# A change to a kernel

A Trainium2 kernel in raw Bass. Each change is traced through the code before it is run; then its result is given, and at the end why.

## The inputs

From the reference program:

~~~python
D_MODEL = 1024
BATCH = 1
SEQ = 256
DEPTH = 2
D_RNN = D_MODEL
N_LRU_BLOCKS = 8
LRU_BLOCK = D_RNN // N_LRU_BLOCKS
CONV_WIDTH = 4
CONV_PAD_LEFT = 1
LRU_C = 8.0
HEAD_DIM = 64
HEADS_PER_GROUP = 4
WINDOWS = (128, 512, 2048)
DILATIONS = (1, 4, 16)
N_GROUPS = len(WINDOWS)
N_ATT_HEADS = N_GROUPS * HEADS_PER_GROUP
ATT_WIDTH = N_ATT_HEADS * HEAD_DIM
ATT_OUT = HEADS_PER_GROUP * HEAD_DIM
ROT_DIM = HEAD_DIM // 4
ROPE_THETA = 500000.0
BAND_BLOCK = 64
N_BRANCHES = 2
IN_WIDTH = 2 * D_RNN + 3 * ATT_WIDTH + N_BRANCHES * D_MODEL
D_FF = 2816
N_EXPERTS = 8
TOP_K = 2
D_EXPERT = 3584
N_DENSE = (DEPTH + 1) // 2
N_MOE = DEPTH // 2
RMS_EPS = 1e-6
kernel_name = "hybrid_rglru_dilated_attn_moe_encoder"
_drawn_inputs = setup_inputs
def setup_inputs(seed: int = 0) -> dict:
    key = jax.random.key(seed)
    ks = jax.random.split(key, 24)
    f32 = jnp.float32
    def nrm(k, shape, fan_in):
        return jax.random.normal(k, shape, f32) * (fan_in ** -0.5)
    u = jax.random.uniform(ks[10], (DEPTH, 2, D_RNN), f32, 0.9, 0.999)
    a0 = u ** (1.0 / LRU_C)
    lru_lambda = jnp.log(a0) - jnp.log1p(-a0)
    return {
        "x": jax.random.normal(ks[0], (BATCH, SEQ, D_MODEL), f32),
        "norm_mix_g": 1.0 + 0.02 * jax.random.normal(ks[1], (DEPTH, D_MODEL), f32),
        "w_in": nrm(ks[2], (DEPTH, D_MODEL, IN_WIDTH), D_MODEL),
        "conv_w": nrm(ks[3], (DEPTH, CONV_WIDTH, D_RNN), CONV_WIDTH),
        "conv_b": 0.02 * jax.random.normal(ks[4], (DEPTH, D_RNN), f32),
        "w_rgate": nrm(ks[5], (DEPTH, 2, N_LRU_BLOCKS, LRU_BLOCK, LRU_BLOCK), LRU_BLOCK),
        "b_rgate": 0.02 * jax.random.normal(ks[6], (DEPTH, 2, D_RNN), f32),
        "w_igate": nrm(ks[7], (DEPTH, 2, N_LRU_BLOCKS, LRU_BLOCK, LRU_BLOCK), LRU_BLOCK),
        "b_igate": 0.02 * jax.random.normal(ks[8], (DEPTH, 2, D_RNN), f32),
        "lru_lambda": lru_lambda,
        "w_proj_lru": nrm(ks[11], (DEPTH, D_RNN, D_MODEL), D_RNN),
        "w_proj_att": nrm(ks[12], (DEPTH, ATT_OUT, D_MODEL), ATT_OUT),
        "w_out": nrm(ks[13], (DEPTH, D_MODEL, D_MODEL), D_MODEL),
        "norm_ffn_g": 1.0 + 0.02 * jax.random.normal(ks[14], (DEPTH, D_MODEL), f32),
        "w_dense_gate": nrm(ks[15], (N_DENSE, D_MODEL, D_FF), D_MODEL),
        "w_dense_up": nrm(ks[16], (N_DENSE, D_MODEL, D_FF), D_MODEL),
        "w_dense_down": nrm(ks[17], (N_DENSE, D_FF, D_MODEL), D_FF),
        "w_router": nrm(ks[18], (N_MOE, D_MODEL, N_EXPERTS), D_MODEL),
        "w_exp_gate": nrm(ks[19], (N_MOE, N_EXPERTS, D_MODEL, D_EXPERT), D_MODEL),
        "w_exp_up": nrm(ks[20], (N_MOE, N_EXPERTS, D_MODEL, D_EXPERT), D_MODEL),
        "w_exp_down": nrm(ks[21], (N_MOE, N_EXPERTS, D_EXPERT, D_MODEL), D_EXPERT),
        "final_norm_g": 1.0 + 0.02 * jax.random.normal(ks[22], (D_MODEL,), f32),
    }
def setup_inputs(seed=0):
    import zlib
    import numpy as np
    out = dict(_drawn_inputs(seed))
    spreads = {}
    factors = {'b_rgate': 3.326, 'b_igate': 2.945, 'final_norm_g': 2.824}
    for name, (base, spread) in spreads.items():
        noise = np.random.default_rng([zlib.crc32(name.encode()), seed]).standard_normal(out[name].shape)
        drawn = base * np.exp(spread * noise) if base else spread * noise
        out[name] = __import__('jax').numpy.asarray(drawn.astype(out[name].dtype))
    for name, factor in factors.items():
        out[name] = (out[name] * factor).astype(out[name].dtype)
    return out
~~~

## The kernel

This version passes the check below. Parts that the changes do not touch are left out, as marked.

~~~python
from collections import deque
from contextlib import ExitStack
import numpy as np
import concourse.bass as bass
from concourse import mybir
F32 = mybir.dt.float32
F32R = mybir.dt.float32r
I32 = mybir.dt.int32
ALU = mybir.AluOpType
ACT = mybir.ActivationFunctionType
AX = mybir.AxisListType
P = 128
D = 1024
KT = D // P
T = 256
TB = T // P
DEPTH = 2
CB = 512
HEADS, SLOTS, GROUPS, DH = 12, 4, 3, 64
QK = 2 * HEADS * DH
VW = HEADS * DH
WINDOWS, DILATIONS = (128, 512, 2048), (1, 4, 16)
UNITS = TB * SLOTS
PAIRS = UNITS // 2
KEYS = T + 2 * P
RES = 4
F_DENSE, F_EXP, EXPERTS = 2816, 3584, 8
EPS = 1e-6
SCALE = DH ** -0.5
NEG = -1e30
PART = 2048
HALF = PART // 2
R = 6
H = 4
LAG = 3
MIXER = ([(("x", n), "n", i) for i in range(2) for n in range(2)]
         + [(("qkv", n), "n", i) for n in range(4) for i in range(2)] + [(("qkv", 4), "h", 0)]
         + [((w, n), "n", i) for w in ("y", "g1", "g0") for n in range(2) for i in range(2)]
         + [(("lru", 0), "n", i) for i in range(2)] + [(("att", 0), "w", 0)]
         + [(("lru", 1), "n", i) for i in range(2)]
         + [(("out", n), "n", i) for n in range(2) for i in range(2)])
DSTEPS = F_DENSE // CB
STRIP = 32
GROUPS_E = 3
CAP = STRIP * GROUPS_E
LANES = P // STRIP
UNITS_E = 2
LANE_W = F_EXP // (UNITS_E * LANES)
UNIT_W = LANES * LANE_W
UNIT_TILES = LANE_W // STRIP
UNIT_PARTS = 2 * KT
def dense_order():
    out = []
    for c in range(DSTEPS + 1):
        kind, parts = ("n", 2) if c < DSTEPS else ("h", 1)
        step = [((w, c), kind, i) for w in ("gate", "up") for i in range(parts)]
        out += sorted(step, key=lambda part: part[2]) if c == 0 else step
        if c:
            out += [(("down", c - 1, n), "n", 0) for n in range(2)]
    return out[:-1] + [(("down", DSTEPS, 0), "s", 0)] + out[-1:]
IN_ORDER = (((1, 0), (1, 1), (0, 0), (0, 1), (1, 2), (0, 2), (0, 3), (1, 3)),
            ((0, 0), (0, 1), (1, 0), (0, 2), (1, 1), (0, 3), (1, 2), (1, 3)))
GATE_PARTS = [2 * (order.index((0, KT // 2 - 1)) + 1) for order in IN_ORDER]
SIDE = LANE_W // 2
PAIRS_E = KT // 2
def expert_order():
    out = [("in", u, 2 * p + k, m) for u in range(UNITS_E) for m, p in IN_ORDER[u] for k in range(2)]
    return out + [("down", d) for d in range(UNITS_E * UNIT_TILES // 2)]
E_ORDER = expert_order()
E_PARTS = len(E_ORDER)
N_IN = E_ORDER.index(("down", 0))
N_DOWN = E_PARTS - N_IN
AT_COMBINE = [2, 2, 4, 4]
WHOLE = N_DOWN // 4 * 4
HID_TURNS = TB * (P // STRIP) ** 2
PUT_OFF = 3
E_TURNS = 4
TURNED_G = GROUPS_E * (P // STRIP)
SLOW = 2
SETS = 4
AHEAD = 4
SLOTS_E = 2 * PAIRS_E + N_DOWN
PAIR_AT = [E_ORDER.index(("in", 0, kt, 0)) for kt in range(0, KT, 2)]
DOWN_AT = [N_IN + d for d in range(N_DOWN)]
assert SLOTS_E % 2 == 0
ROW_ACT = 12
ROW_DVE = 6
BY_GROUP = (2, 0, 1)
def schedule():
    steps = []
    def norm_half(k, n):
        steps.extend([("xg", k, n), ("sq", k, n)])
    norm_half(0, 0)
    steps.append(("tn", 0, 0))
    norm_half(0, 1)
    for L in range(DEPTH):
        side = {}
        def at(gap, *what):
            side.setdefault(gap, []).extend(what)
        if L == 0:
            for i in range(4):
                at(1 + i / 2, ("rate", i))
        at(3, ("evac", ("x", 0)))
        at(4, ("tx", 0), ("evac", ("x", 1)), ("conv", 0))
        at(5, ("tx", 1), ("lg", 0, 0), ("conv", 1))
        at(6, ("evac", ("qkv", 0)), ("conv", 2), ("lg", 0, 1))
        at(7, ("conv", 3), ("lg", 0, 2))
        at(8, ("evac", ("qkv", 1)), ("lg", 0, 3))
        at(10, ("evac", ("qkv", 2)))
        for i, gap in enumerate((11, 11.5, 14)):
            at(gap, ("rope", i))
        at(12, ("evac", ("qkv", 3)), ("lg", 1, 0))
        at(13, ("evac", ("qkv", 4)), ("lg", 1, 1))
        at(14, ("lg", 1, 2))
        at(14.5, ("lg", 1, 3))
        at(15, ("evac", ("y", 0)))
        at(17, ("evac", ("y", 1)))
        for (d, hf), (tanh, decay, root, scan) in zip(
                ((0, 0), (0, 1), (1, 0), (1, 1)),
                ((8, 8.5, 9.5, 10), (10.5, 11, 12, 12.5), (13.5, 14, 15, 15.5), (16.5, 17, 17.5, 18))):
            at(tanh, ("la", d, hf))
            at(decay + (d == 1 and hf == 0) / 2, ("lx", d, hf))
            at(decay, ("le", d, hf))
            at(root, ("lb", d, hf))
            at(scan, ("ls", d, hf))
        at(16, ("ty", 0))
        at(18, ("ty", 1))
# ... lines 128 to 186 left out
                    steps.append(("evac", L, name))
                if name[0] == "down" and name[1] == DSTEPS:
                    norm_half(2, 0)
                elif j == len(order) - 1:
                    norm_half(2, 1)
                if ended and name == ("gate", DSTEPS):
                    steps.append(("th", L, DSTEPS - 1))
    return steps + [("rl", 0), ("tn", 2 * DEPTH - 1, 1), ("rl", 1), ("rs", 2 * DEPTH - 1)]
STEPS = schedule()
def tables():
    half_at, last_half, pair, freed, kinds = {}, {}, {}, {}, {}
    uses, ring = [0, 0, 0], {2: 0, 3: 1}
    todo = []
    for L in range(DEPTH):
        todo += [((L, n), k, i, 2) for n, k, i in MIXER]
        if L == 0:
            todo += [((L, n), k, i, 3) for n, k, i in dense_order()]
    for j, (key, kind, i, width) in enumerate(todo):
        half_at[key, i], last_half[key] = 2 * j, 2 * j + 2
        if key not in kinds:
            kinds[key] = kind
            pair[key], freed[key] = [], []
            for _ in range(2 if kind in "ws" else 1):
                if key[1][0] == "lru":
                    p = 2
                else:
                    p = ring[width] % width
                    ring[width] += 1
                pair[key].append(p)
                freed[key].append(uses[p])
                uses[p] += TB
    turn, n = {}, 0
    highs, h = {}, 0
    count = {"tn": 2, "tx": 2, "ty": 2, "tq": 1, "ap": 2, "av": 1, "tm": 2, "th": 2}
    for s in STEPS:
        if s[0] in count:
            turn[s] = n
            n += count[s[0]]
        if s[0] in ("tn", "av", "tm", "th", "tc"):
            h += count.get(s[0], 1)
            highs[s] = h
    return half_at, last_half, pair, freed, kinds, turn, n, 2 * len(todo), highs
HALF_AT, LAST_HALF, PAIR, FREED, KIND, TURN, N_TURN, N_HALF, HIGHS = tables()
STATIC_PARTS = N_HALF // 2
assert E_PARTS % SLOW == 0 and LANE_W % STRIP == 0 and UNIT_W <= PART
WIDE = R + H
RING = WIDE + 1
def wide_ring():
    loads = [(STATIC_PARTS + R - 1 - i) // R for i in range(R)] + [0] * (RING - R)
    place, value = [], []
    for m in range(EXPERTS * E_PARTS):
        p = (STATIC_PARTS + m) % R if m < R else m if m < RING else place[m - RING]
        loads[p] += 1
        place.append(p)
        value.append(16 * loads[p])
    return place, value, loads
PLACE, LANDED_AT, LOADS = wide_ring()
C_ID, C_IOTA, C_BEFORE, C_ONES = 0, P, 2 * P, 3 * P
C_MASK = 4 * P
C_COS = C_MASK + TB * KEYS
C_SIN = C_COS + TB * 8
C_LOW = C_SIN + TB * 8
C_END = C_LOW + EXPERTS * EXPERTS
V_CONVW = 0
V_CONVB = V_CONVW + DEPTH * 4 * KT
V_BR = V_CONVB + DEPTH * KT
V_BI = V_BR + DEPTH * 2 * KT
V_LAM = V_BI + DEPTH * 2 * KT
V_ROUTER = V_LAM + DEPTH * 2 * KT
V_END = V_ROUTER + KT * EXPERTS
def build(nc, stream, e_in, e_down, gates_w, x_in, norms, consts_in, vecs_in, out, tokens, table):
    with ExitStack() as ctx:
        def keep(name, shape, dt=F32, into=ctx):
            return into.enter_context(nc.sbuf_tensor(name, shape, dt))
        def sem(name):
            return ctx.enter_context(nc.semaphore(name))
        keep("front", [P, 480])
        with ExitStack() as m:
            wide = keep("wide", [P, WIDE, PART], into=m)
        raw = keep("raw", [P, R, PART])
        w_hi = keep("w_hi", [P, H, HALF], F32R)
        w_lo = keep("w_lo", [P, H, HALF], F32R)
        x = keep("x", [P, TB, D])
        with ExitStack() as m:
            sums_a = keep("sums_a", [P, SETS // 2, 4, CB], into=m)
        a_hi = keep("a_hi", [P, KT, T], F32R)
        a_lo = keep("a_lo", [P, KT, T], F32R)
        xn = keep("xn", [P, TB, D])
        gain = keep("gain", [P, D])
        const = keep("const", [P, C_END])
        vec = keep("vec", [P, V_END])
        NC = DEPTH * 2 * KT
        rate = keep("rate", [P, 3, NC])
        small = keep("small", [P, 64])
        keep("back", [P, 16])
        with ExitStack() as m:
            wg = keep("wg", [P, 2, 2, KT, P], into=m)
        with ExitStack() as m:
            sm = keep("sm", [P, 2, 2, KEYS], into=m)
            pt = [keep(f"pt{i}", [P, KEYS // P, P], into=m) for i in range(2)]
            att_hi = keep("att_hi", [P, 2, T], F32R, m)
            att_lo = keep("att_lo", [P, 2, T], F32R, m)
        with ExitStack() as m:
            picked = keep("picked", [P, 2 * TB, D], into=m)
        with ExitStack() as m:
            sums_w = keep("sums_w", [P, SETS // 2, 4, CB], into=m)
        keep("wg_place", [P, 4 * KT * P])
        arena = ExitStack()
        with arena:
            qk = keep("qk", [P, TB, QK], into=arena)
            v = keep("v", [P, TB, VW], into=arena)
            gy = keep("gy", [P, KT, T], into=arena)
            with ExitStack() as m:
                rg = keep("rg", [P, KT, T], into=m)
                ig = keep("ig", [P, KT, T], into=m)
                root = keep("root", [P, 4, T], into=m)
            with ExitStack() as m:
                qkT = keep("qkT", [P, HEADS // 2, 2, T], into=m)
                sg0 = keep("sg0", [P, TB, D], into=m)
            keep("u_place", [P, 2 * KT * T + 4 * T], into=arena)
            with ExitStack() as m:
                xT = keep("xT", [P, KT, T + 3], into=m)
                keep("xT_end", [P, 104], into=m)
                xc = keep("xc", [P, KT, T], into=m)
            with ExitStack() as m:
                lru_lo = keep("lru_lo", [P, KT, T], F32R, m)
                keep("gap", [P, 128], into=m)
                lru_hi = keep("lru_hi", [P, KT, T], F32R, m)
        with ExitStack() as m:
            hid = [keep(f"hid{i}", [P, TB, CB], into=m) for i in range(2)]
            hidT = keep("hidT", [P, 4, T], into=m)
            hT_hi = [keep(f"hT_hi{i}", [P, 4, T], F32R, m) for i in range(2)]
            hT_lo = [keep(f"hT_lo{i}", [P, 4, T], F32R, m) for i in range(2)]
        with ExitStack() as m:
            with ExitStack() as m2:
                extra = keep("extra", [P, PART], into=m2)
            xs = keep("xs", [P, TB, D], into=m)
            gTs = [keep(f"gT{i}", [P, KT, CAP], into=m) for i in range(2)]
            fetched = keep("fetched", [P, D], into=m)
            eh = [keep(f"eh{i}", [P, LANE_W], into=m) for i in range(GROUPS_E)]
            hT = keep("hT", [P, UNITS_E * UNIT_TILES, CAP], into=m)
            with ExitStack() as m2:
                spare = keep("spare", [P, 4, CB], into=m2)
            y_hi = keep("y_hi", [P, D], F32R, m)
            y_lo = keep("y_lo", [P, D], F32R, m)
            yt = keep("yt", [P, CB], into=m)
            y_end = keep("y_end", [P, CB], into=m)
            sel = keep("sel", [P, TB, CAP], into=m)
            selT = keep("selT", [P, T], F32R, m)
            index = keep("index", [P, 1], I32, m)
            keep("sel_end", [P, 63], into=m)
            rows = keep("rows", [P, T], into=m)
# ... lines 339 to 359 left out
        bank = [ctx.enter_context(nc.psum_tensor(f"bank{i}", [P, CB], F32)) for i in range(4)]
        mid = ctx.enter_context(nc.psum_tensor("mid", [P, 2, CB], F32))
        turn = [ctx.enter_context(nc.psum_tensor(f"turn{i}", [P, CB], F32)) for i in range(2)]
# ... lines 363 to 366 left out
        def acc(p, b):
            return mid[:, b, :] if p == 2 else bank[2 * p + b][:, :]
# ... lines 369 to 371 left out
        before = const[:, C_BEFORE:C_BEFORE + P]
# ... lines 373 to 397 left out
        s_wg = sem("gate_weights_landed")
        landed = [sem(f"part_landed{i}") for i in range(RING)]
        first_rows = sem("first_rows_of_last_sum")
        hi_ready = sem("hi_ready")
# ... lines 402 to 464 left out
        index_ready = sem("row_numbers_ready")
        stored = sem("tokens_stored")
        rows_landed = sem("expert_rows_landed")
        g_turned = sem("expert_rows_turned")
# ... lines 469 to 492 left out
        def product_done(eng, key):
            eng.wait_ge(used, LAST_HALF[key])
        def bank_full(eng, idx):
            eng.wait_ge(turned, idx + 1)
        def bank_read(eng, idx):
            eng.wait_ge(turn_free[idx % 2], idx // 2 + 1)
# ... lines 499 to 510 left out
        def split_lo(dve, h):
            part = h // 2
            lo = (h % 2) * HALF
            dve.wait_ge(hi_ready, h + 1)
            nc.vector.tensor_tensor(w_lo[:, h % H, :], raw[:, part % R, lo:lo + HALF],
                                    w_hi[:, h % H, :].bitcast(F32), ALU.subtract).then_inc(lo_ready, 1)
        def half_of(key, part):
            return HALF_AT[key, part]
        def scans_done(L, d, hf):
            return (L * 2 + d) * KT + 4 * (hf + 1)
        def evac_value(key, n=0):
            return FREED[key][n] + TB
        def evacuated(eng, key, n=0):
            eng.wait_ge(pair_free[PAIR[key][n]], evac_value(key, n))
        def mid_before(L, use):
            lru = min(use, 8)
            at_ = use - lru
            return L * (8 + PAIRS) + use, L * (8 * 4 + UNITS) + 4 * lru + 2 * at_
        def by_residue(a):
            return a.rearrange("p n (j r) -> p n r j", r=RES)
        def xslice(n):
            return slice(n * CB, (n + 1) * CB)
        gain_row, ones_row = qk[0:1, 0, 0:D], qk[0:1, 1, 0:P]
        def x_done(eng, k, n, b):
            L = (k - 1) // 2
            if k == 0:
                eng.wait_ge(s_x[n], 16)
                return
            if k % 2:
                key = (L, ("out", n))
            else:
                key = (L, ("down", DSTEPS, 0) if n == 0 else ("down", DSTEPS - 1, 1))
            eng.wait_ge(pair_free[PAIR[key][0]], FREED[key][0] + b + 1)
        U0 = N_HALF
        E_LAST = EXPERTS * E_PARTS
        ROUNDS = [0, EXPERTS, 2 * EXPERTS + 1]
        def each_expert(eng, pas):
            if pas == 0:
                for e in range(EXPERTS):
                    yield e
            else:
                with eng.Fori(0, EXPERTS) as e:
                    yield e
        FETCHES = [0, EXPERTS - 1, 2 * EXPERTS - 1]
        ENDS = ((0, 0, early[0]), (1, 0, early[1]), (0, 1, early[2]), (1, 1, late[0]))
        def column(e):
            return slice(e, e + 1) if type(e) is int else bass.ds(e, 1)
        def is_first(pas, e):
            return pas == 0 and type(e) is int and e == 0
        def is_last(pas, e):
            return pas == 0 and type(e) is int and e == EXPERTS - 1
        def outputs_from(pas):
            return (-EXPERTS, 1, EXPERTS + 2)[pas]
        def turns_from(pas):
            return E_TURNS * outputs_from(pas)
        def seven(pas, e):
            return pas == 0 and not is_last(pas, e)
        def gT_of(pas, e):
            return gTs[e % 2] if pas == 0 else gTs[0]
        def weights_of(pas, i, e):
            if pas:
                return raw[:, i % SLOW, :]
            if e or i >= R:
                return place_of(PLACE[e * E_PARTS + i])
            return raw[:, PLACE[i], :]
        def place_of(p):
            return extra[:, :] if p == WIDE else wide[:, p, :]
        def set_of(n):
            n = n % SETS
            return (sums_a, sums_w)[n // (SETS // 2)][:, n % (SETS // 2), :, :]
        def gate_sets(n):
            return [set_of(m)[:, j:j + 2, :].rearrange("p j f -> p (j f)")[:, 0:LANES * SIDE].rearrange(
                "p (r f) -> p r f", r=LANES) for m in (n, n + 1) for j in (0, 2)]
        def slot_of(e, i):
            what, *which = E_ORDER[i]
            if what == "down":
                return e * SLOTS_E + 2 * PAIRS_E + which[0]
            return e * SLOTS_E + which[1]
        def split(pas, e, u):
            return seven(pas, e) and u == 0
        gate_banks = (turn[0], turn[1], *early)
        down_banks = (turn[0], turn[1], early[2])
        def part_landed(eng, pas, i, e):
            if pas == 0:
                m = e * E_PARTS + i
                eng.wait_ge(landed[PLACE[m]], LANDED_AT[m])
            else:
                p = i % SLOW
                eng.wait_ge(landed[p], 16 * (LOADS[p] + (pas - 1) * E_LAST // SLOW + i // SLOW + 1)
                            + e * (16 * E_PARTS // SLOW))
        def expert_part(i, e):
            if E_ORDER[i][0] == "in":
                return e_in[e * N_IN + i, :, :], UNIT_W
            return e_down[e * N_DOWN + (i - N_IN), :, :], PART
        block = ctx.enter_context(nc.Block())
        @block.sync
        def _(sp):
            def load(slot_, part):
                sp.dma_start(raw[:, slot_, :], stream[part, :, :]).then_inc(landed[slot_], 16)
            def load_x(n):
                sp.dma_start(x[:, :, xslice(n)], x_in.rearrange("(b p) d -> p b d", p=P)[:, :, xslice(n)]
                             ).then_inc(s_x[n], 16)
            load_x(0)
            sp.dma_start(raw[:, 0, 0:HALF], stream[0, :, 0:HALF]).then_inc(first_landed, 16)
            sp.dma_start(raw[:, 0, HALF:PART], stream[0, :, HALF:PART]).then_inc(landed[0], 16)
            load_x(1)
            for i in range(1, R):
                load(i, i)
            with sp.Fori(1, STATIC_PARTS // R) as j:
                for i in range(R):
                    sp.wait_ge(lo_ready, 2 * R * j + 2 * (i + 1) - 2 * R)
                    load(i, j * R + i)
            for part in range(STATIC_PARTS // R * R, STATIC_PARTS):
                sp.wait_ge(lo_ready, 2 * (part - R + 1))
                load(part % R, part)
            def load_expert(place, slot_, i, e):
                source, w = expert_part(i, e)
                sp.dma_start(place[:, 0:w], source).then_inc(landed[slot_], 16)
            for m in range(R):
                sp.wait_ge(lo_ready, 2 * (STATIC_PARTS + m - R + 1))
                load_expert(raw[:, PLACE[m], :], PLACE[m], m, 0)
            def expert_loads(u0):
                with sp.Fori(0, EXPERTS - 1) as e:
                    for i in range(E_PARTS):
                        sp.wait_ge(used, u0 + i + 1 + e * E_PARTS)
                        if i + SLOW < E_PARTS:
                            load_expert(raw[:, i % SLOW, :], i % SLOW, i + SLOW, e)
                        else:
                            load_expert(raw[:, i % SLOW, :], i % SLOW, i + SLOW - E_PARTS, e + 1)
                for i in range(E_PARTS - SLOW):
                    sp.wait_ge(used, u0 + E_LAST - E_PARTS + i + 1)
                    load_expert(raw[:, i % SLOW, :], i % SLOW, i + SLOW, EXPERTS - 1)
            for m in range(R, E_LAST):
                if m == WIDE:
                    sp.wait_ge(stored, 16)
                    sp.wait_ge(g_full, 2)
                else:
                    sp.wait_ge(used, U0 if m < WIDE else U0 + m - RING + 1)
                load_expert(place_of(PLACE[m]), PLACE[m], m % E_PARTS, m // E_PARTS)
            sp.wait_ge(route_ready, 1)
            n = sp.value_load(most_i[0:1, 0:1], min_val=0, max_val=T)
            with sp.If(n > CAP):
                sp.wait_ge(used, U0 + E_LAST)
                sp.dma_start(xs[:, :, :], tokens.rearrange("(b p) d -> p b d", p=P)).then_inc(xs_back, 16)
                for pas in (1, 2):
                    for i in range(SLOW):
                        sp.wait_ge(used, U0 + pas * E_LAST)
                        load_expert(raw[:, i, :], i, i, 0)
                    expert_loads(U0 + pas * E_LAST)
            for i, (b, n) in enumerate(((0, 0), (0, 1), (1, 0))):
                sp.wait_ge(done, i + 1)
                sp.dma_start(out[b * P:(b + 1) * P, xslice(n)], xn[:, b, xslice(n)]).then_inc(out_sem, 16)
            sp.wait_ge(out_sem, 16 * 2 * TB)
        @block.gpsimd
        def _(pool):
            def load_gain(k):
                pool.dma_start(gain[:, :], norms[k:k + 1, :].to_broadcast([P, D])).then_inc(s_gain, 16)
            pool.wait_ge(landed[R - 1], 16)
            pool.dma_start(wg[:, :, :, :, :].rearrange("p a b n d -> p (a b n d)"),
                           gates_w[0, :, :]).then_inc(s_wg, 16)
            pool.dma_start(const[:, P:C_END], consts_in[:, P:C_END]).then_inc(s_const, 16)
            for s in STEPS:
                if s[0] == "xg" and s[2] == 1:
                    pool.wait_ge(xn_ready, 2 * TB * (s[1] + 1))
                    load_gain(s[1] + 1)
                elif s == ("evac", 0, ("out", 0)):
                    product_done(pool, (0, ("att", 0)))
                    pool.dma_start(wg[:, :, :, :, :].rearrange("p a b n d -> p (a b n d)"),
                                   gates_w[1, :, :]).then_inc(s_wg, 16)
            pool.wait_ge(ms_ready, 2 * DEPTH)
            nc.gpsimd.memset(slot[:, :, :], -1.0).then_inc(blank, 1)
            nc.gpsimd.memset(share[:, :, :], 0.0).then_inc(blank, 1)
            nc.gpsimd.memset(selT[:, :].bitcast(F32), 0.0).then_inc(selT_ready, 1)
            for n in range(2):
                nc.gpsimd.memset(spare[:, 2 * n:2 * n + 2, :], 0.0).then_inc(selT_ready, 1)
            pool.wait_ge(s_gain, 16 * 2 * DEPTH)
            pool.wait_ge(xs_ready, 2 * TB)
            pool.dma_start(tokens.rearrange("(b p) d -> p b d", p=P), xs[:, :, :]).then_inc(stored, 16)
            nc.gpsimd.memset(y_rows[:, :], 0.0).then_inc(row_blank, 1)
            pool.wait_ge(row_blank, 1)
            pool.dma_start(table[0:1, :], y_rows[0:1, :]).then_inc(row_stored, 16)
            pool.wait_ge(stored, 16)
            def fetch(n, e):
                pool.wait_ge(index_ready, n + 1 + e)
                nc.gpsimd.indirect_dma_start(fetched[0:CAP, :], None, tokens,
                                             bass.IndirectOffsetOnAxis(ap=index[0:CAP, 0:1], axis=0)).then_inc(rows_landed, 16)
# ... lines 697 to 711 left out
            def times_gain(pas):
                for n_ in range(2):
                    pool.wait_ge(summed, 4 * (outputs_from(pas) + EXPERTS) + 2 * n_ + 2)
                    nc.gpsimd.tensor_tensor(picked[:, 0, xslice(n_)], x[:, 1, xslice(n_)], gain[:, xslice(n_)],
                                            ALU.mult).then_inc(gained, 1)
# ... lines 717 to 733 left out
            def turn_high(dst, src, idx):
                bank_full(act, idx)
                nc.scalar.activation(dst, src, ACT.Copy).then_inc(turn_hi, 1)
                hi[0] += 1
            ahead = [0]
            def split_half():
                if ahead[0] < N_HALF:
                    split_hi(act, ahead[0])
                ahead[0] += 1
            def square(k, n, b, place, ready=sq_sum):
                if n == 0 and b == 0 and k:
                    act.wait_ge(ms_ready, k)
                nc.scalar.activation(place, x[:, b, xslice(n)], ACT.Square,
                                     accum_out=ss[:, n, b:b + 1]).then_inc(ready, 1)
            def deviation(k):
                act.wait_ge(ms_ready, k + 1)
                nc.scalar.activation(sd, ms, ACT.Sqrt).then_inc(sd_ready, 1)
# ... lines 751 to 956 left out
                    def piece(dst, src):
                        nc.scalar.activation(dst, src, ACT.Copy).then_inc(row_act, 1)
# ... lines 959 to 999 left out
            def last_deviation(b):
                act.wait_ge(ms_ready, 2 * DEPTH + b + 1)
                nc.scalar.activation(sd[:, b:b + 1], ms[:, b:b + 1], ACT.Sqrt).then_inc(sd_ready, 1)
            def last_quarter():
                act.wait_ge(gained, 2)
                act.wait_ge(rstd_ready, 2 * DEPTH + 2)
                nc.scalar.activation(xn[:, 1, xslice(1)], picked[:, 0, xslice(1)], ACT.Copy,
                                     scale=rstd[:, 1:2]).then_inc(last_done, 1)
                act.wait_ge(last_done, 1)
                act.dma_start(out[P:2 * P, xslice(1)], xn[:, 1, xslice(1)]).then_inc(out_sem, 16)
# ... lines 1010 to 1040 left out
            def turn_bank(idx):
                if idx >= 2:
                    pe.wait_ge(turn_free[idx % 2], idx // 2)
                return turn[idx % 2]
# ... lines 1045 to 1086 left out
            def stay_busy(times):
                key = (DEPTH - 1, ("out", 0))
                evacuated(pe, key)
                for _ in range(times):
                    nc.tensor.matmul(acc(PAIR[key][0], 1)[:, 0:2 * P], ident, const[:, 0:2 * P],
                                     start=True, stop=True)
# ... lines 1093 to 1271 left out
            def gather(j):
                for k in range(4):
                    kt = 4 * j + k
                    for b in range(TB):
                        ins = nc.tensor.matmul(late[1 + j][:, k * CAP:(k + 1) * CAP], xs[:, b, kt * P:(kt + 1) * P],
                                               sel[:, b, :], start=b == 0, stop=b == TB - 1)
                ins.then_inc(g_full, 1)
            def combine(i):
                b, n = i // 2, i % 2
                rows = selT[:, b * P:(b + 1) * P]
                nc.tensor.matmul(turn[i % 2][:, :], rows, y_hi[:, xslice(n)], start=True, stop=False)
                nc.tensor.matmul(turn[i % 2][:, :], rows, y_lo[:, xslice(n)], start=False,
                                 stop=True).then_inc(e_turned, 1)
            def strip(s_):
                return slice(STRIP * s_, STRIP * (s_ + 1))
# ... lines 1287 to 1289 left out
                def outputs_ready(e):
                    pe.wait_ge(y_act, 4 * (y0 + 1) + e * 4)
                    pe.wait_ge(y_dve, 3 * (y0 + 1) + e * 3)
# ... lines 1293 to 1332 left out
                                def four(place, h_, moving, opens=True, closes=True):
                                    for r in range(LANES):
                                        ins = nc.tensor.matmul(place[strip(r), :], h_, moving[:, r, :],
                                                               start=opens and kt < 2, stop=closes and kt >= KT - 2)
                                    return ins
# ... lines 1338 to 1392 left out
                                def term(bank_, lane, h_, b_, from_=0, to=N_DOWN - 1):
                                    return nc.tensor.matmul(bank_[strip(lane), :], h_, b_, start=d == from_, stop=d == to)
# ... lines 1395 to 1460 left out
        def _(dve):
            links = [0]
            hi = [0]
            def link(ins):
                ins.then_inc(chain, 1)
                links[0] += 1
                dve.wait_ge(chain, links[0])
            def turn_low(dst, dst_hi, src, idx):
                hi[0] += 1
                dve.wait_ge(turn_hi, hi[0])
                nc.vector.tensor_tensor(dst, src, dst_hi.bitcast(F32),
                                        ALU.subtract).then_inc(turn_free[idx % 2], 1)
# ... lines 1473 to 1480 left out
            def rates(stage):
                r0, r1, r2 = rate[:, 0, :], rate[:, 1, :], rate[:, 2, :]
                TERMS = 9
# ... lines 1484 to 1509 left out
            def split_half():
                if ahead[0] < N_HALF:
                    split_lo(dve, ahead[0])
                ahead[0] += 1
            last_sum = {}
            nc.vector.memset(ones_row, 1.0).then_inc(ones_ready, 1)
            for s in STEPS:
# ... lines 1517 to 1664 left out
                elif kind == "rope":
                    _, L, i = s
                    z = qk[:, :, :].rearrange("p b (h w) -> p b h w", w=DH)
                    NH = QK // DH
# ... lines 1669 to 1672 left out
                    W = TB * NH * 8
# ... lines 1674 to 1830 left out
            def select(col):
                for b in range(TB):
                    nc.vector.tensor_scalar(sel[:, b, :], iota[:, 0:CAP], slot[:, b, col], None,
                                            ALU.is_equal).then_inc(sel_ready, 1)
# ... lines 1835 to 1848 left out
            def add_output(n, b, half, place, col):
                dve.wait_ge(e_turned, n)
                xs_ = x[:, b, xslice(half)]
                nc.vector.scalar_tensor_tensor(out=xs_, in0=place, scalar=share[:, b, col],
                                               in1=xs_, op0=ALU.mult, op1=ALU.add).then_inc(summed, 1)
            def experts(pas):
# ... lines 1855 to 1867 left out
                def step(ins, n):
                    ins.then_inc(pick_s, 1)
                    dve.wait_ge(pick_s, n)
                def find_picks():
                    ok, val, hit, sh = (code[:, i, :, :] for i in range(4))
                    first, rest, s_first, s_rest = (pick[:, i, :] for i in range(4))
                    ranks_ = slot[:, :, 1:EXPERTS]
                    for e in range(EXPERTS - 1):
                        ins = nc.vector.tensor_scalar(val[:, :, e:e + 1], ranks_[:, :, e:e + 1], 1.0 + e * CAP, None,
                                                      ALU.add)
                        ins.then_inc(pick_s, 1)
                    step(nc.vector.tensor_scalar(ok, ranks_, float(CAP), None, ALU.is_lt), EXPERTS)
                    step(nc.vector.tensor_tensor(ok, ok, mask[:, :, 0:EXPERTS - 1], ALU.mult), EXPERTS + 1)
                    step(nc.vector.tensor_tensor(val, val, ok, ALU.mult), EXPERTS + 2)
                    step(nc.vector.tensor_tensor(sh, share[:, :, 1:EXPERTS], ok, ALU.mult), EXPERTS + 3)
                    step(nc.vector.tensor_reduce(first, val, AX.X, ALU.max), EXPERTS + 4)
                    step(nc.vector.tensor_reduce(rest, val, AX.X, ALU.add), EXPERTS + 5)
                    step(nc.vector.tensor_tensor(rest, rest, first, ALU.subtract), EXPERTS + 6)
                    for b in range(TB):
                        step(nc.vector.tensor_scalar(hit[:, b, :], val[:, b, :], first[:, b:b + 1], None,
                                                     ALU.is_equal), EXPERTS + 7 + b)
                    step(nc.vector.tensor_tensor(hit, hit, sh, ALU.mult), EXPERTS + 9)
                    step(nc.vector.tensor_reduce(s_first, hit, AX.X, ALU.add), EXPERTS + 10)
                    step(nc.vector.tensor_reduce(s_rest, sh, AX.X, ALU.add), EXPERTS + 11)
                    step(nc.vector.tensor_tensor(s_rest, s_rest, s_first, ALU.subtract), EXPERTS + 12)
                    for k in range(2):
                        nc.vector.tensor_copy(pick_i[:, k, :], pick[:, k, :]).then_inc(pick_ready, TB)
# ... lines 1895 to 1923 left out
                def hidden_sums(e, u):
                    dve.wait_ge(hT_turned, GROUPS_E * (q0 + u + 1 + e * UNITS_E))
                    half = UNIT_TILES // 2
                    strip_sums(hT[:, u * UNIT_TILES:(u + 1) * UNIT_TILES, :].rearrange("p (d c) t -> p d c t", c=2),
                               [sT[:, j, u * half:(u + 1) * half, :] for j in range(4)],
                               h_sums, 4 * (q0 + u + e * UNITS_E))
                def gathered_sums(e):
                    if e == 0:
                        dve.wait_ge(g_ready, 2)
                    else:
                        dve.wait_ge(g_turned, TURNED_G * e)
                        dve.wait_ge(w_sums_used, (e - 1) * SLOTS_E + 2 * PAIRS_E)
                    strip_sums(gT_of(pas, e)[:, :, :].rearrange("p (d c) t -> p d c t", c=2),
                               [gS[:, j, :, :] for j in range(4)], x_sums, 4 * e)
                def combine_gate(e):
                    k = e
                    g0, g1, g2, g3, _ = gate_banks
                    p1, p5, b_, c_ = (part_sum[:, j, :] for j in range(4))
                    low, high = eh[0], eh[1]
                    def pair(a):
                        return a.rearrange("p (n c) -> p n c", n=2)
                    def twice(a):
                        return a.rearrange("p (o c) -> p o c", o=1).to_broadcast([P, 2, SIDE])
                    dve.wait_ge(gate_copied, 2 * (k + 1))
                    if k:
                        dve.wait_ge(hT_turned, GROUPS_E * UNITS_E * k)
                    nc.vector.tensor_tensor(pair(low[:, :]), pair(g0[:, 0:LANE_W]), twice(p1), ALU.add).then_inc(gate_sums, 1)
                    nc.vector.tensor_tensor(c_, g2[:, SIDE:LANE_W], p5, ALU.add).then_inc(gate_sums, 1)
                    dve.wait_ge(gate_sums, 5 * k + 1)
                    nc.vector.tensor_tensor(b_, g3[:, 0:SIDE], low[:, SIDE:LANE_W], ALU.add).then_inc(gate_sums, 1)
                    dve.wait_ge(gate_sums, 5 * k + 2)
                    nc.vector.tensor_tensor(low[:, SIDE:LANE_W], low[:, SIDE:LANE_W], c_, ALU.add).then_inc(gate_sums, 1)
                    dve.wait_ge(gate_sums, 5 * k + 3)
                    nc.vector.tensor_tensor(pair(high[:, :]), pair(g1[:, 0:LANE_W]), twice(b_), ALU.add).then_inc(gate_sums, 1)
                def gating(e, u):
                    done_ = GROUPS_E * (q0 + u)
                    step_e = GROUPS_E * UNITS_E
                    dve.wait_ge(used, U0 + pas * E_LAST + (u + 1) * UNIT_PARTS + e * E_PARTS)
                    for n_, t_ in enumerate(BY_GROUP):
                        dve.wait_ge(e_silu, done_ + n_ + 1 + e * step_e)
                        nc.vector.tensor_tensor(eh[t_][:, :], late[t_][:, 0:LANE_W], eh[t_][:, :],
                                                ALU.mult).then_inc(e_hid, 1)
                    for n_, t_ in enumerate(BY_GROUP):
                        dve.wait_ge(e_hid, done_ + n_ + 1 + e * step_e)
                        nc.vector.transpose(
                            hT[:, u * UNIT_TILES:(u + 1) * UNIT_TILES, STRIP * t_:STRIP * (t_ + 1)],
                            eh[t_][:, :].rearrange("p (k f) -> p k f", f=STRIP)).then_inc(hT_turned, 1)
                def weight_sums(e, parts):
                    def first_sums(i):
                        n = slot_of(e, i)
                        if E_ORDER[i][0] == "in":
                            t1, t3, _, _ = gate_sets(n)
                            if n >= SETS:
                                dve.wait_ge(w_sums_used, n - SETS + 2)
                            upper, lower_ = (weights_of(pas, i + j, e)[:, 0:UNIT_W].rearrange("p (r f) -> p r f", r=LANES)
                                             for j in range(2))
                            part_landed(dve, pas, i, e)
                            nc.vector.tensor_tensor(t1, upper[:, :, SIDE:LANE_W], upper[:, :, 0:SIDE],
                                                    ALU.subtract).then_inc(w_first, 1)
                            part_landed(dve, pas, i + 1, e)
                            nc.vector.tensor_tensor(t3, lower_[:, :, SIDE:LANE_W], upper[:, :, SIDE:LANE_W],
                                                    ALU.subtract).then_inc(w_first, 1)
                        else:
                            blocks = weights_of(pas, i, e).rearrange("p (c n f) -> p c n f", c=2, n=2)
                            part_landed(dve, pas, i, e)
                            if n >= SETS:
                                dve.wait_ge(w_sums_used, n - SETS + 1)
                            nc.vector.tensor_tensor(set_of(n)[:, 0:2, :], blocks[:, :, 1, :], blocks[:, 0, :, :],
                                                    ALU.subtract).then_inc(w_first, 1)
                    def third_sum(i):
                        n = slot_of(e, i)
                        w_ = weights_of(pas, i, e)
                        if E_ORDER[i][0] == "in":
                            _, t3, t2, _ = gate_sets(n)
                            dve.wait_ge(w_first, n + 2)
                            nc.vector.tensor_tensor(t2, t3, w_[:, 0:UNIT_W].rearrange("p (r f) -> p r f", r=LANES)[:, :, 0:SIDE],
                                                    ALU.add).then_inc(w_second, 2)
                        else:
                            dve.wait_ge(w_first, n + 1)
                            nc.vector.tensor_tensor(set_of(n)[:, 2, :], set_of(n)[:, 1, :], w_[:, 0:CB],
                                                    ALU.add).then_inc(w_second, 1)
                    def last_sum(i):
                        n = slot_of(e, i)
                        if E_ORDER[i][0] == "in":
                            _, _, t2, t4 = gate_sets(n)
                            own_ = weights_of(pas, i + 1, e)[:, 0:UNIT_W].rearrange("p (r f) -> p r f", r=LANES)
                            dve.wait_ge(w_second, n + 2)
                            nc.vector.tensor_tensor(t4, own_[:, :, 0:SIDE], t2, ALU.subtract).then_inc(w_sums, 2)
                        else:
                            dve.wait_ge(w_second, n + 1)
                            nc.vector.tensor_tensor(set_of(n)[:, 3, :], weights_of(pas, i, e)[:, 2 * CB:3 * CB],
                                                    set_of(n)[:, 2, :], ALU.subtract).then_inc(w_sums, 1)
                    for at_, i in enumerate(parts):
                        first_sums(i)
                        if at_:
                            last_sum(parts[at_ - 1])
                        third_sum(i)
                    last_sum(parts[-1])
                def turn_selection(n, e):
# ... lines 2023 to 2034 left out
                for e in each_expert(dve, pas):
                    if is_last(pas, e):
                        most_reg.append(dve.value_load(most_i[0:1, 0:1], min_val=0, max_val=T))
                    if is_first(pas, e):
                        weight_sums(e, PAIR_AT[0:1])
                        gathered_sums(e)
                    if pas == 0 and e:
# ... lines 2042 to 2051 left out
                        dve.wait_ge(row_act, before_a + 5)
                        nc.vector.tensor_tensor(yt[0:2 * STRIP, :], b0[0:2 * STRIP, :], yt[0:2 * STRIP, :],
                                                ALU.add).then_inc(row_dve, 1)
                        if seven(pas, e):
                            weight_sums(e, PAIR_AT[0:1])
                        dve.wait_ge(row_act, before_a + 10)
                        nc.vector.tensor_tensor(high_0[0:CAP, :], high_0[0:CAP, :], low_0[0:CAP, :],
                                                ALU.add).then_inc(row_dve, 1)
                        dve.wait_ge(row_stored, 16 * e)
                        dve.wait_ge(row_act, before_a + 11)
                        dve.wait_ge(row_dve, before_d + 3)
                        nc.vector.tensor_tensor(y_rows[0:CAP, xslice(0)], yt[0:CAP, :], low_1[0:CAP, :],
                                                ALU.add).then_inc(row_dve, 1)
                        dve.wait_ge(row_act, before_a + 12)
                        dve.wait_ge(row_dve, before_d + 4)
                        nc.vector.tensor_tensor(y_rows[0:CAP, xslice(1)], high_0[0:CAP, :], high_1[0:CAP, :],
                                                ALU.add).then_inc(row_dve, 1)
                    elif pas:
                        output(e)
                        for m in range(4):
                            add_output(t0 + m + 1 + e * E_TURNS, m // 2, m % 2, turn[m % 2][:, :],
                                       column(e))
                    if seven(pas, e):
                        for at_ in range(1, 2 if e == 0 else PAIRS_E):
                            weight_sums(e, PAIR_AT[at_:at_ + 1])
                    dve.wait_ge(rows_turned, TURNED_G * (c0 + 1) + e * TURNED_G)
                    dve.wait_ge(selT_ready, 3)
                    nc.vector.tensor_copy(selT[0:CAP, :], rows[0:CAP, :]).then_inc(selT_ready, 1)
                    if not is_last(pas, e):
                        dve.wait_ge(g_full, 2 * (pas + 1))
                        select(column(e + 2))
                        dve.wait_ge(selT_ready, pas * EXPERTS + 4 + e)
                        turn_selection(c0 + 2, e)
                        dve.wait_ge(rows_turned, TURNED_G * (c0 + 2) + e * TURNED_G)
                        nc.vector.tensor_tensor(weighed[0:CAP, :], rows[0:CAP, :], number[0:CAP, :],
                                                ALU.mult).then_inc(index_s, 1)
                        dve.wait_ge(index_s, 2 * FETCHES[pas] + 1 + e * 2)
                        nc.vector.tensor_reduce(row_sum[0:CAP, :], weighed[0:CAP, :], AX.X,
                                                ALU.add).then_inc(index_s, 1)
                        dve.wait_ge(index_s, 2 * FETCHES[pas] + 2 + e * 2)
                        nc.vector.tensor_scalar(index[0:CAP, :], row_sum[0:CAP, :], -1.0, 0.0, ALU.add,
                                                ALU.max).then_inc(index_ready, 1)
                    if is_first(pas, e):
                        find_picks()
                    if seven(pas, e):
                        if e == 0:
                            weight_sums(e, PAIR_AT[2:4])
                        combine_gate(e)
                        gating(e, 0)
                        hidden_sums(e, 0)
                        turn_fetched(e)
                        if seven(pas, e + 1):
                            gathered_sums(e + 1)
                        weight_sums(e, DOWN_AT[0:AHEAD])
                        gating(e, 1)
                        weight_sums(e, DOWN_AT[AHEAD:N_DOWN // 2])
                        hidden_sums(e, 1)
                        weight_sums(e, DOWN_AT[N_DOWN // 2:])
                    else:
                        for u in range(UNITS_E):
                            if is_last(pas, e) and u == UNITS_E - 1:
                                add_picked()
                            gating(e, u)
                    if pas and not is_last(pas, e):
                        dve.wait_ge(used, U0 + pas * E_LAST + N_IN + e * E_PARTS)
                        turn_fetched(e)
            def ends(pas):
                y0, te = outputs_from(pas), turns_from(pas) + EXPERTS * E_TURNS
                last = slice(EXPERTS, EXPERTS + 1)
                dve.wait_ge(picked_added, 2 * TB)
                if pas == 0:
                    dve.wait_ge(rows_done, 1)
                else:
                    dve.wait_ge(used, U0 + (pas + 1) * E_LAST)
                nc.vector.tensor_copy(y_end[0:CAP, :], turn[0][0:CAP, :]).then_inc(y_dve, 1)
                dve.wait_ge(used, U0 + (pas + 1) * E_LAST)
                dve.wait_ge(y_act, 4 * (y0 + EXPERTS) + 4)
                half = yt[0:2 * STRIP, :]
                nc.vector.tensor_tensor(half, turn[1][0:2 * STRIP, :], half, ALU.add).then_inc(y_dve, 2)
                for i in range(4):
                    add_output(te + i + 1, *ENDS[i], last)
                if pas:
                    dve.wait_ge(final_sum, 4 * (pas + 1))
            def last_norm():
                dve.wait_ge(s_gain, 16 * 2 * DEPTH)
                def mean(b):
                    one = slice(b, b + 1)
                    dve.wait_ge(final_sum, TB + 1 + b)
                    link(nc.vector.tensor_tensor(ms[:, one], ss[:, 0, one], ss[:, 1, one], ALU.add))
                    nc.vector.tensor_scalar(ms[:, one], ms[:, one], 1.0 / D, EPS, ALU.mult, ALU.add).then_inc(ms_ready, 1)
                def inverse(b):
                    one = slice(b, b + 1)
                    dve.wait_ge(sd_ready, 2 * DEPTH + b + 1)
                    nc.vector.reciprocal(rstd[:, one], sd[:, one]).then_inc(rstd_ready, 1)
                    dve.wait_ge(rstd_ready, 2 * DEPTH + b + 1)
                def scaled(b, n):
                    nc.vector.scalar_tensor_tensor(
                        out=xn[:, b, xslice(n)], in0=x[:, b, xslice(n)], scalar=rstd[:, b:b + 1],
                        in1=gain[:, xslice(n)], op0=ALU.mult, op1=ALU.mult).then_inc(done, 1)
# ... lines 2151 to 2175 left out
def pack_cols(w, kt, cols):
    return w.reshape(kt, P, cols).transpose(1, 0, 2)
def part_of(w, kind, i):
    if kind == "s":
        return pack_cols(w, 2, D).reshape(P, 2, 2, CB).transpose(0, 2, 1, 3).reshape(P, PART)
    kt = {"n": 4, "h": 8, "w": 2}[kind]
    return pack_cols(w[i * kt * P:(i + 1) * kt * P], kt, w.shape[1]).reshape(P, PART)
def weight_stream(inp):
    out = np.empty((STATIC_PARTS, P, PART), np.float32)
    n = 0
    def put(*part):
        nonlocal n
        out[n] = part_of(*part)
        n += 1
# ... lines 2190 to 2223 left out
def expert_weights(inp):
# ... lines 2225 to 2229 left out
    return (np.ascontiguousarray(both).reshape(EXPERTS * N_IN, P, UNIT_W),
            np.ascontiguousarray(down).reshape(EXPERTS * N_DOWN, P, PART))
def token_order():
    return np.arange(T).reshape(T // RES, RES).transpose().reshape(T)
# ... lines 2234 to 2256 left out
def by_channel(a):
    a = a.reshape(a.shape[:-1] + (a.shape[-1] // P, P))
    return np.moveaxis(a, -1, 0).reshape(P, -1)
def kernel(**inputs):
# ... lines 2261 to 2277 left out
    aps = [nc.dram_tensor(f"in_{k}", a.shape, mybir.dt.from_np(a.dtype), kind="ExternalInput").ap()
           for k, a in arrays.items()]
    out = nc.dram_tensor("out_x", (T, D), F32, kind="ExternalOutput").ap()
    tokens = nc.dram_tensor("tokens", (T, D), F32, kind="Internal").ap()
    table = nc.dram_tensor("table", (1 + (EXPERTS - 1) * CAP, D), F32, kind="Internal").ap()
# ... lines 2283 to 2286 left out
~~~

## The check

Each version is built for the chip and then run in the instruction-level simulator with its race detector on. The run must end, and the outputs must be finite and agree with the reference within bounds. A version can fail by a data race, a semaphore race, a deadlock, NaN or inf, wrong values, a read of memory that it has not written, or a refusal by the build. The simulator fills memory that was never written with NaN and refuses most reads of bytes that still belong to an earlier tile.

## Change 1, to the kernel above

~~~diff
--- before.py
+++ after.py
@@ -77,8 +77,8 @@
 E_TURNS = 4
 TURNED_G = GROUPS_E * (P // STRIP)
 SLOW = 2
-SETS = 4
-AHEAD = 4
+SETS = 3
+AHEAD = 3
 SLOTS_E = 2 * PAIRS_E + N_DOWN
 PAIR_AT = [E_ORDER.index(("in", 0, kt, 0)) for kt in range(0, KT, 2)]
 DOWN_AT = [N_IN + d for d in range(N_DOWN)]
@@ -230,7 +230,7 @@
 STATIC_PARTS = N_HALF // 2
 assert E_PARTS % SLOW == 0 and LANE_W % STRIP == 0 and UNIT_W <= PART
 WIDE = R + H
-RING = WIDE + 1
+RING = WIDE + 2
 def wide_ring():
     loads = [(STATIC_PARTS + R - 1 - i) // R for i in range(R)] + [0] * (RING - R)
     place, value = [], []
@@ -268,7 +268,8 @@
         w_lo = keep("w_lo", [P, H, HALF], F32R)
         x = keep("x", [P, TB, D])
         with ExitStack() as m:
-            sums_a = keep("sums_a", [P, SETS // 2, 4, CB], into=m)
+            sums_a = keep("sums_a", [P, 4, CB], into=m)
+            extra_a = keep("extra_a", [P, PART], into=m)
         a_hi = keep("a_hi", [P, KT, T], F32R)
         a_lo = keep("a_lo", [P, KT, T], F32R)
         xn = keep("xn", [P, TB, D])
@@ -289,7 +290,7 @@
         with ExitStack() as m:
             picked = keep("picked", [P, 2 * TB, D], into=m)
         with ExitStack() as m:
-            sums_w = keep("sums_w", [P, SETS // 2, 4, CB], into=m)
+            sums_w = keep("sums_w", [P, SETS - 1, 4, CB], into=m)
         keep("wg_place", [P, 4 * KT * P])
         arena = ExitStack()
         with arena:
@@ -574,10 +575,10 @@
                 return place_of(PLACE[e * E_PARTS + i])
             return raw[:, PLACE[i], :]
         def place_of(p):
-            return extra[:, :] if p == WIDE else wide[:, p, :]
+            return wide[:, p, :] if p < WIDE else (extra, extra_a)[p - WIDE][:, :]
         def set_of(n):
             n = n % SETS
-            return (sums_a, sums_w)[n // (SETS // 2)][:, n % (SETS // 2), :, :]
+            return sums_w[:, n - 1, :, :] if n else sums_a[:, :, :]
         def gate_sets(n):
             return [set_of(m)[:, j:j + 2, :].rearrange("p j f -> p (j f)")[:, 0:LANES * SIDE].rearrange(
                 "p (r f) -> p r f", r=LANES) for m in (n, n + 1) for j in (0, 2)]
@@ -641,8 +642,9 @@
                     sp.wait_ge(used, u0 + E_LAST - E_PARTS + i + 1)
                     load_expert(raw[:, i % SLOW, :], i % SLOW, i + SLOW, EXPERTS - 1)
             for m in range(R, E_LAST):
-                if m == WIDE:
-                    sp.wait_ge(stored, 16)
+                if WIDE <= m < RING:
+                    if m == WIDE:
+                        sp.wait_ge(stored, 16)
                     sp.wait_ge(g_full, 2)
                 else:
                     sp.wait_ge(used, U0 if m < WIDE else U0 + m - RING + 1)
@@ -1973,7 +1975,7 @@
                         n = slot_of(e, i)
                         if E_ORDER[i][0] == "in":
                             t1, t3, _, _ = gate_sets(n)
-                            if n >= SETS:
+                            if n + 2 > SETS:
                                 dve.wait_ge(w_sums_used, n - SETS + 2)
                             upper, lower_ = (weights_of(pas, i + j, e)[:, 0:UNIT_W].rearrange("p (r f) -> p r f", r=LANES)
                                              for j in range(2))
~~~

### Trace

**Step 1. The hunks.**
- `SETS` and `AHEAD` go from 4 to 3. This touches `set_of`, the `w_sums_used` thresholds and the split of `DOWN_AT`.
- `RING = WIDE + 2` lengthens `landed`, `PLACE`, `LANDED_AT` and `LOADS`.
- `sums_a` shrinks to one set, and a new `extra_a` of `[P, PART]` follows it under `a_hi`/`a_lo`.
- `sums_w` is `SETS - 1` sets, over `wg`, the attention tiles and `picked`.
- `place_of` maps place 11 to `extra_a`. `set_of` maps set 0 to `sums_a` and sets 1 and 2 to `sums_w`.
- The load loop handles `m` = 10 and 11 apart from the rest.
- The wait condition for "in" parts becomes `n + 2 > SETS`.

**Step 2. Space and aliases.** Per partition, `sums_a` was 2·4·512·4 = 16 KiB. It is now 8 KiB, and `extra_a` is 2048·4 = 8 KiB. `a_hi` is 8·256·4 = 8 KiB and so is `a_lo`, so `sums_a` lies on `a_hi` and `extra_a` on `a_lo`. `sums_w` is 2·4·512·4 = 16 KiB as before, equal to `wg_place` (4·8·128·4). No address after these moves, and nothing grows.

**Step 3. Does the DMA into `extra_a` overtake readers of `a_lo`?** For `m` = 10, `sp.wait_ge(stored, 16)` and `sp.wait_ge(g_full, 2)` run. For `m` = 11, the second wait runs again on the same queue, already met. `g_full` is attached to the last matmul of each `gather(j)`. The Trainium skill states that matmuls complete in program order and that an engine-attached increment fires at completion, so matmuls issued earlier have finished reading `a_lo`. In the printed lines, old sets 0 and 1 also wrote all of `a_hi`/`a_lo` once routing was over, so that memory was already given to the experts. No printed line reads `a_lo` later; the body of the PE program is partly left out.

**Step 4. Ring arithmetic.** R = 6, WIDE = 10, RING = 12. Parts 6 to 9 wait for `used >= U0`. Parts 10 and 11 fill `extra` and `extra_a`. Part 12 reuses `place[0]` and waits for U0+12−12+1 = U0+1, so part 0 has been used. The last part, 367, goes where part 355 was and waits for U0+356. `landed` has RING entries, and `place_of(11)` indexes the tuple at 1. These agree.

**Step 5. Sizes for the set ring.** LANE_W = 3584/8 = 448, UNIT_TILES = 14, N_DOWN = 14, SLOTS_E = 8+14 = 22. Pair slots of expert e are 22e+0, 2, 4, 6, each taking n and n+1; down slots are 22e+8 to 22e+21. With three sets, 22e shifts by 1 mod 3 per expert. `set_of(n + 1)` wraps by itself, so a pair may start at any set.

**Step 6. Does an "in" pair wait for enough?** Slots n and n+1 overwrite n−3 and n−2. Slots 0 to n−2 used is a count of n−1, and the line waits for `n - SETS + 2` = n−1. For n = 0, 2 > 3 is false and both sets are fresh. For n = 2, 4 > 3 holds and the wait is for 1: slot 3 lies on slot 0, slot 2 is fresh. The threshold protects the bytes and matches the new condition.

**Step 7. Down slots.** n = 8, 9, 10 at e = 0 wait for 6, 7, 8, so for slots 5, 6, 7, which belong to gate pairs; `gating(e, 0)` lies ahead of them on this queue. n = 11 waits for slot 8 (d = 0). DOWN 3 to 6 need d = 0 to 3 used, all from unit 0 (d < 7), whose `hidden_sums(e, 0)` is already issued. Within `weight_sums`, `first_sums` of slot n precedes `last_sum` of slot n−1. Slot n−3 got its `last_sum` during the turn of slot n−2, so it is complete in time. A one-slot lag against three sets leaves room.

**Step 8. Is there the same room for pairs?** The loop is
`first_sums(i)`, `if at_: last_sum(parts[at_ - 1])`, `third_sum(i)`, and after the loop `last_sum(parts[-1])`.
A call with one pair ends with its own `last_sum`, so `PAIR_AT[0:1]` and `PAIR_AT[at_:at_+1]` leave nothing pending. The exception is at e = 0: `weight_sums(e, PAIR_AT[2:4])`, two pairs in one call.

By hand:
- Turn 0, pair n = 4. `first_sums` waits for `w_sums_used >= 3`, so for pairs 0 and 1, whose sums are complete from earlier calls. t1 and t3 go to slot 4 (set 1). `third_sum` writes t2 into slot 5 (set 2). t4 is not yet written, and `w_sums` is not yet raised for this pair.
- Turn 1, pair n = 6. `first_sums` comes first: 8 > 3, so `dve.wait_ge(w_sums_used, 6 - 3 + 2)`, that is 5. Slots 0 to 3 give only 4, so the fifth must come from use of pair n = 4.
- The `last_sum` of pair n = 4, which writes t4 and carries `.then_inc(w_sums, 2)`, stands behind that wait on the same queue.

In the old version this wait was 6−4+2 = 4, met by pairs 0 and 1 alone.

**Step 9. Can the fifth count arrive without `last_sum`?** The PE lines that wait for the sums and raise `w_sums_used` are left out. To raise it for slot 4 early, the PE would have to act on `w_first` or `w_second` for t1 and t3 and release that slot alone. The printed accounting speaks against it: for a pair, `w_second` and `w_sums` rise by 2 at once, and only `last_sum` raises `w_sums`, the published completion. On that accounting, DVE waits for PE's use of pair 4, and PE waits for a `w_sums` that DVE has not issued. DVE waits hold its queue, so nothing behind them runs.

**Step 10. Remaining places.** At e = 0, pair n = 2 now waits for pair 0's use. Pair 0's `last_sum` and `gathered_sums(0)` are already issued, so its inputs are ready; the PE order ahead of it is left out. For e ≥ 1, pair n = 22e waits for 22e−1, one down slot later than before, amid the row sums; the PE tail there is left out too. At its first write, set 1 now lies on `wg`/attention memory instead of `a_lo`, and those tiles belong to layer work that feeds the router. None of these yields a certain fault from printed lines.

**Step 11. Weighing.** The ring extension and aliases hold on the printed lines. The fault met first is the wait for 5 in the second turn of `weight_sums(e, PAIR_AT[2:4])` at expert 0, ahead of the `last_sum` that the count depends on. It does not depend on timing. The one escape is a per-slot early release on the unseen PE lines. The forecast is that DVE and PE stop on each other during the first expert.

Verdict before the run: it deadlocks (chance of passing: 8 in 100).

### Result

The version deadlocked.

~~~text
DeadlockException: Deadlock detected!
simulate(): machine quiescent with 46 timeline(s) still parked — deadlock:
  core 0 I-16527: parked on SemWait { wait: SyncWait { sync_type: semaphore, id: 190, ant_name: Some("weight_sums_used"), wait_mode: sem_ge_imm, wait_value: Some(5), wait_reg: None }, receive_overhead_ns: 11 }
  core 0 I-186: parked on SemWait { wait: SyncWait { sync_type: semaphore, id: 127, ant_name: Some("halves_used"), wait_mode: sem_ge_imm, wait_value: Some(214), wait_reg: None }, receive_overhead_ns: 0 }
  core 0 I-2061: parked on SemWait { wait: SyncWait { sync_type: semaphore, id: 206, ant_name: Some("output_rows_vector_steps"), wait_mode: sem_ge_imm, wait_value: Some(6), wait_reg: None }, receive_overhead_ns: 8 }
  core 0 I-3334: parked on SemWait { wait: SyncWait { sync_type: semaphore, id: 127, ant_name: Some("halves_used"), wait_mode: sem_ge_imm, wait_value: Some(216), wait_reg: None }, receive_overhead_ns: 8 }
  core 0 I-8292: parked on SemWait { wait: SyncWait { sync_type: semaphore, id: 189, ant_name: Some("weight_sums_ready"), wait_mode: sem_ge_imm, wait_value: Some(6), wait_reg: None }, receive_overhead_ns: 29 }
[cut]
~~~

## Trying a fix

Steps 8 and 9 found it. `weight_sums_used` parked at 5 is pair n = 6's `6 - SETS + 2`; `weight_sums_ready` parked at 6 is the count pair n = 4's `last_sum` would supply. That sum must be issued before `first_sums` of pair 6; no other printed call takes two pairs.

~~~diff
--- before.py
+++ after.py
@@ -2098,5 +2098,6 @@
                     if seven(pas, e):
                         if e == 0:
-                            weight_sums(e, PAIR_AT[2:4])
+                            for at_ in range(2, PAIRS_E):
+                                weight_sums(e, PAIR_AT[at_:at_ + 1])
                         combine_gate(e)
                         gating(e, 0)
~~~

Pair 4 now raises `w_sums` from 4 to 6 before the wait for 5, and no threshold, count or byte of space changes. The risk is a fault hidden behind this one: for experts 1 to 6 pair 3 needs the first slot of pair 2 released before the selection work, and the PE order there is left out. A first load into `extra_a` or a later reuse could also race. Both look likely to hold, since the row sums come before those pairs. Chance of passing: 79 in 100.

The patched version passed the check.

The run confirms that issuing pair 4's `last_sum` ahead of pair 6's `first_sums` ends the deadlock and that the order for experts 1 to 6, which the forecast guessed from left-out lines, holds in the simulator; it was not run on a chip. The patch cures the fault: every reuse wait stays. It gives up only the lag of one pair at expert 0. No printed line shows another place to mend.

## Why change 1 failed

The rule comes from the code: a wait on an engine's queue must not depend, directly or through another engine, on a later instruction of that queue. In the kernel before the change, `SETS` = 4 made the threshold for n = 6 equal to 4, which pairs 0 and 1 meet alone. A chip would hang too, since the Trainium skill's page "Debugging Trainium Hangs" names unsatisfiable semaphore waits as a cause of hangs; not run.

The trace in hindsight. The forecast was right, and step 8 decided it.

One point of step 1 is false: `RING = WIDE + 2` lengthens `landed` and `LOADS`, but `PLACE` and `LANDED_AT` keep one entry per expert part and change only in value. The verdict does not rest on it.

Step 9 rested on left-out lines, the consumer's waits and its increments of `w_sums_used`. The message closes the escape of an early per-slot release. Steps 3 and 10 also leaned on left-out code, for `a_lo` readers and for the PE order. The patched version still has the twelve-place ring, `extra_a` and the moved sets, so the simulator found no fault there; that settles nothing about a chip.

To carry over. When a buffer ring shrinks under a software-pipelined loop, recompute each reuse wait for every call that handles several items, and check that the count it needs does not depend, directly or through another engine, on an instruction that stands behind that wait on the same queue. Here only the one call with two pairs, at expert 0, failed, because each pair takes two of three sets.
